# A change to a kernel

A Trainium2 kernel in Tile for eight cores. Each change is traced through the code before it is run; then its result is given, and at the end why.

## The inputs

From the reference program:

~~~python
D_MODEL = 2048
BATCH = 1
SEQ = 256
DEPTH = 2
CHUNK = 64
N_MIXERS = 2
N_A = (DEPTH + N_MIXERS - 1) // N_MIXERS
N_B = DEPTH // N_MIXERS
A_HEADS = 16
A_HEAD_DIM = D_MODEL // A_HEADS
A_LEFT_CHUNKS = 8
A_PAD = A_LEFT_CHUNKS * CHUNK
A_BAND = (A_LEFT_CHUNKS + 1) * CHUNK
A_REL_CLIP = 128
B_HEADS = 8
B_QK_DIM = D_MODEL // (2 * B_HEADS)
B_V_DIM = 2 * B_QK_DIM
Q_BLOCK = 128
T5_BUCKETS = 32
T5_MAX_DIST = 128
D_FF = 4 * D_MODEL
EPS = 1e-6
NEG_INF = -1e30
kernel_name = "hybrid_chunkband_diffattn_sqrelu_trunk"
_drawn_inputs = setup_float32
def setup_float32(seed: int = 0) -> dict:
    key = jax.random.key(0)
    ks = jax.random.split(key, 12)
    f32 = jnp.float32
    x = jax.random.normal(ks[0], (BATCH, SEQ, D_MODEL), f32)
    norm_g = 1.0 + 0.05 * jax.random.normal(ks[1], (DEPTH, 4, D_MODEL), f32)
    a_w_qkv = jax.random.normal(ks[2], (N_A, D_MODEL, 3 * D_MODEL), f32) * D_MODEL ** -0.5
    a_w_o = jax.random.normal(ks[3], (N_A, D_MODEL, D_MODEL), f32) * D_MODEL ** -0.5
    a_rel_bias = 0.5 * jax.random.normal(ks[4], (N_A, 2 * A_REL_CLIP + 1, A_HEADS), f32)
    b_w_qkv = jax.random.normal(ks[5], (N_B, D_MODEL, 3 * D_MODEL), f32) * D_MODEL ** -0.5
    b_w_o = jax.random.normal(ks[6], (N_B, D_MODEL, D_MODEL), f32) * D_MODEL ** -0.5
    b_lambda = 0.1 * jax.random.normal(ks[7], (N_B, 4, B_QK_DIM), f32)
    b_subln_g = 1.0 + 0.05 * jax.random.normal(ks[8], (N_B, B_V_DIM), f32)
    t5_bias = 0.5 * jax.random.normal(ks[9], (T5_BUCKETS, B_HEADS), f32)
    w_up = jax.random.normal(ks[10], (DEPTH, D_MODEL, D_FF), f32) * D_MODEL ** -0.5
    w_down = jax.random.normal(ks[11], (DEPTH, D_FF, D_MODEL), f32) * D_FF ** -0.5
    return {"x": x, "norm_g": norm_g, "a_w_qkv": a_w_qkv, "a_w_o": a_w_o,
            "a_rel_bias": a_rel_bias, "b_w_qkv": b_w_qkv, "b_w_o": b_w_o,
            "b_lambda": b_lambda, "b_subln_g": b_subln_g, "t5_bias": t5_bias,
            "w_up": w_up, "w_down": w_down}
def setup_float32(seed=0):
    import zlib
    import numpy as np
    out = dict(_drawn_inputs(seed))
    spreads = {}
    factors = {}
    for name, (base, spread) in spreads.items():
        noise = np.random.default_rng([zlib.crc32(name.encode()), seed]).standard_normal(out[name].shape)
        drawn = base * np.exp(spread * noise) if base else spread * noise
        out[name] = jnp.asarray(drawn.astype(out[name].dtype))
    for name, factor in factors.items():
        out[name] = (out[name] * factor).astype(out[name].dtype)
    return out
def setup_inputs():
    return {k: jnp.asarray(v).astype(jnp.bfloat16) for k, v in setup_float32(0).items()}
~~~

## The kernel

This version passes the check below.

~~~python
import math
import numpy as np
import concourse.bass as bass
from concourse import mybir
from concourse.masks import make_identity
F32 = mybir.dt.float32
BF = mybir.dt.bfloat16
ALU = mybir.AluOpType
ACT = mybir.ActivationFunctionType
AX = mybir.AxisListType
D = 2048
EPS = 1e-6
NEG = -1e30
GROUPS = [list(range(8))]
ALL = ("core_a", "core_b", "hbm")
T5_RUNS = [(0, 165, 15), (165, 192, 14), (192, 210, 13), (210, 224, 12), (224, 233, 11),
           (233, 240, 10), (240, 244, 9), (244, 248, 8), (248, 249, 7), (249, 250, 6),
           (250, 251, 5), (251, 252, 4), (252, 253, 3), (253, 254, 2), (254, 255, 1),
           (255, 256, 0), (256, 257, 17), (257, 258, 18), (258, 259, 19), (259, 260, 20),
           (260, 261, 21), (261, 262, 22), (262, 263, 23), (263, 267, 24), (267, 271, 25),
           (271, 278, 26), (278, 287, 27), (287, 301, 28), (301, 319, 29), (319, 346, 30),
           (346, 383, 31)]
def input_shard_spec():
    return {
        "a_w_o": (None, ALL, None),
        "b_w_o": (None, ALL, None),
        "a_rel_bias": (None, None, ALL),
        "t5_bias": (None, ALL),
        "w_up": (None, None, ALL),
        "w_down": (None, ALL, None),
    }
def kernel(tc, ins, outs):
    nc = tc.nc
    from contextlib import ExitStack
    with ExitStack() as es:
        _body(tc, nc, ins, outs, es)
def _body(tc, nc, ins, outs, es):
    out = outs[0]
    const = es.enter_context(tc.sbuf_pool(name="const", bufs=1))
    wpool = es.enter_context(tc.sbuf_pool(name="wts", bufs=1))
    work = es.enter_context(tc.sbuf_pool(name="work", bufs=2))
    dram = es.enter_context(tc.tile_pool(name="dram", bufs=1, space=bass.MemoryType.DRAM))
    psb = es.enter_context(tc.psum_pool(name="psb", bufs=4))
    psa = es.enter_context(tc.psum_pool(name="psa", bufs=2))
    psn = es.enter_context(tc.psum_pool(name="psn", bufs=2))
    nc.scalar.preload_act_table_set("natural_log_exp_and_others")
    xs = [work.tile([128, D], BF, tag="po", name=f"x_{h}") for h in range(2)]
    nc.sync.dma_start(out=xs[0][:, 0:1024], in_=ins["x"][0, 0:128, 0:1024])
    g_raw = const.tile([128, 128], BF, name="g_raw")
    nc.scalar.dma_start(out=g_raw[:], in_=ins["norm_g"].rearrange("l i (c p) -> (l i c) p", p=128))
    nc.scalar.dma_start(out=xs[0][:, 1024:2048], in_=ins["x"][0, 0:128, 1024:2048])
    rb = const.tile([1, 257, 2], BF, name="rb")
    nc.scalar.dma_start(out=rb[:], in_=ins["a_rel_bias"][:, :, :])
    pid = nc.sync.partition_id()
    inflight = []
    moved = [0]
    T_LOAD = 11.5
    def wload(dst, src, depth):
        i = nc.sync.dma_start(out=dst, in_=src)
        if len(inflight) >= depth:
            tc.add_manual_dep(i.ins, inflight[-depth].ins.name,
                              mybir.DependencyInfo(mybir.DependencyClass.Sync, mybir.DependencyReason.DATA),
                              reason="pace weight loads")
        inflight.append(i)
        moved[0] += 1
    def avail():
        return T_LOAD + 0.82 * moved[0] + 0.9
    wq, wv, wo, wu, wd, at = {}, {}, {}, {}, {}, {}
    x16 = []
    def load_attn(layer, depth):
        nm = "a" if layer == 0 else "b"
        src = ins[f"{nm}_w_qkv"][0].rearrange("(c p) (j n) -> p c j n", p=128, j=3)
        wq[layer], wv[layer] = [], []
        for i in range(4):
            t = wpool.tile([128, 4, 2, 256], BF, tag="wq", bufs=8, name=f"wq{layer}_{i}")
            for j in range(2):
                wload(t[:, :, j, :], src[:, 4 * i:4 * i + 4, j, bass.ds(pid * 256, 256)], depth)
            wq[layer].append(t)
            at["q", layer, i] = avail()
            if (layer, i) == (0, 2):
                nc.sync.dma_start(out=xs[1][:], in_=ins["x"][0, 128:256, :])
                moved[0] += 2
        for i in range(4):
            t = wpool.tile([128, 4, 256], BF, tag="wv", bufs=8, name=f"wv{layer}_{i}")
            wload(t[:], src[:, 4 * i:4 * i + 4, 2, bass.ds(pid * 256, 256)], depth)
            wv[layer].append(t)
            at["v", layer, i] = avail()
        for h in range(2 if layer == 0 else 0):
            t = work.tile([128, 256], BF, tag="x16", bufs=2, name=f"x16_{h}")
            nc.sync.dma_start(out=t[:], in_=ins["x"][0, bass.ds(pid * 16 + 128 * h, 16), :].rearrange(
                "t (b f) -> (t b) f", b=8))
            x16.append(t)
        t = wpool.tile([128, 2, D], BF, tag="wo", bufs=2, name=f"wo{layer}")
        for n in range(2):
            for k in range(2):
                wload(t[:, k, n * 1024:(n + 1) * 1024],
                      ins[f"{nm}_w_o"][0, k * 128:(k + 1) * 128, n * 1024:(n + 1) * 1024], depth)
        wo[layer] = t
        at["o", layer] = avail()
    def load_up(layer, i, depth):
        src = ins["w_up"][layer].rearrange("(c p) n -> p c n", p=128)
        t = wpool.tile([128, 16, 256], BF, tag="wm", bufs=8, name=f"wu{layer}_{i}")
        for j in range(4):
            wload(t[:, 4 * j:4 * j + 4, :], src[:, 4 * j:4 * j + 4, i * 256:(i + 1) * 256], depth)
        wu[layer, i] = t
        at["u", layer, i] = avail()
    def load_down(layer, i, depth):
        src = ins["w_down"][layer].rearrange("(k p) n -> p k n", p=128)
        t = wpool.tile([128, 8, 512], BF, tag="wm", bufs=8, name=f"wd{layer}_{i}")
        for j in range(4):
            wload(t[:, 2 * j:2 * j + 2, :], src[:, 2 * j:2 * j + 2, i * 512:(i + 1) * 512], depth)
        wd[layer, i] = t
        at["d", layer, i] = avail()
    load_attn(0, 5)
    idb = const.tile([128, 128], BF, name="idb")
    make_identity(nc, idb[:])
    flip = const.tile([128, 128], BF, name="flip")
    nc.gpsimd.memset(flip[:], 0.0)
    nc.gpsimd.affine_select(out=flip[:], in_=flip[:], compare_op=ALU.not_equal, fill=1.0,
                            base=-127, pattern=[[1, 128]], channel_multiplier=1)
    ones = const.tile([128, 128], BF, name="ones")
    nc.vector.memset(ones[:], 1.0 / D)
    onec = const.tile([128, 1], BF, name="onec")
    nc.vector.memset(onec[:], 1.0 / 256)
    one128 = const.tile([128, 128], F32, name="one128")
    nc.vector.memset(one128[:], 1.0)
    def gb(l, i):
        return gT[:, 4 * l + i, :].unsqueeze(2).broadcast_to([128, 16, 16])
    def bt(r):
        return r[:].unsqueeze(1).broadcast_to([128, 16, 16])
    epsc = const.tile([128, 1], F32, name="epsc")
    nc.vector.memset(epsc[:], EPS)
    def rsqrt(r, st):
        nc.scalar.activation(r, st, ACT.Ln, bias=epsc[:])
        nc.scalar.activation(r, r, ACT.Exp, scale=-0.5)
    sel8 = const.tile([128, 8, 128], BF, name="sel8")
    nc.vector.memset(sel8[:], 0.0)
    wz = const.tile([128, 512], BF, name="wz")
    nc.vector.memset(wz[:], 0.0)
    def keep_warm(n):
        for k in range(n):
            pw = psb.tile([128, 512], F32, tag="b", name="pw")
            nc.tensor.matmul(pw[:], lhsT=wz[:, 0:128], rhs=wz[:], start=True, stop=True)
    keep_warm(5)
    gp = psn.tile([128, 128], BF, tag="n", name="gp")
    nc.tensor.transpose(gp[:], g_raw[:], idb[:])
    gT = const.tile([128, 8, 16], F32, name="gT")
    nc.vector.tensor_copy(gT[:].rearrange("p a c -> p (a c)"), gp[:])
    def behind(i, j):
        tc.add_manual_dep(i.ins, j.ins.name,
                          mybir.DependencyInfo(mybir.DependencyClass.NoSync, mybir.DependencyReason.DATA),
                          reason="order")
    order = {}
    def first_norm(h):
        x = xs[h]
        yield (0.0, 0.0, 0, 9.5 + 9.0 * h)
        ya = [work.tile([128, 8, 128], BF, tag="ag", bufs=6, name="y0") for _ in range(2)]
        ss = work.tile([128, 2], F32, tag="ss", name="ss")
        for q in range(4):
            yield (0.26, 0.0, 0, 11.4 + 8.8 * h + 0.6 * (q // 2))
            pt = psb.tile([128, 4, 128], BF, tag="b", name="px")
            for k in range(4):
                c = 4 * q + k
                nc.tensor.transpose(pt[:, k, :], x[:, c * 128:(c + 1) * 128], idb[:])
            s = slice(4 * (q % 2), 4 * (q % 2) + 4)
            if q != 1:
                order["y0", h] = nc.vector.tensor_tensor(
                    out=ya[q // 2][:, s, :], in0=pt[:],
                    in1=gT[:, 0, 4 * q:4 * q + 4].unsqueeze(2).broadcast_to([128, 4, 128]), op=ALU.mult)
            else:
                for k in range(4):
                    i = nc.scalar.activation(ya[0][:, 4 + k, :], pt[:, k, :], ACT.Copy, scale=gT[:, 0, 4 + k:5 + k])
        for j in range(2):
            junk = work.tile([128, 1024], BF, tag="xn", bufs=1, name="junk")
            k = nc.scalar.activation(junk[:], x[:, j * 1024:(j + 1) * 1024], ACT.Square, accum_out=ss[:, j:j + 1])
            if j == 0:
                behind(k, i)
        r = work.tile([128, 1], F32, tag="r0", name="r0")
        nc.vector.tensor_tensor(out=r[:], in0=ss[:, 0:1], in1=ss[:, 1:2], op=ALU.add)
        nc.scalar.activation(r[:], r[:], ACT.Ln, bias=epsc[:], scale=1.0 / D)
        nc.scalar.activation(r[:], r[:], ACT.Exp, scale=-0.5)
        dg = work.tile([128, 128], F32, tag="dg", bufs=1, name="dg")
        nc.vector.tensor_scalar(dg[:], idb[:], r[:], None, op0=ALU.mult)
        R = work.tile([128, 8, 16], F32, tag="R", bufs=4, name="R")
        spawn(5 + h, spread(dg, R, h))
        return (lambda c: ya[c // 8][:, c % 8, :]), R
    def spread(dg, R, h):
        yield (0.3, 0.0, 0, 16.5 + 9.5 * h)
        pr = psn.tile([128, 128], F32, tag="n", name="pr")
        nc.tensor.matmul(pr[:], lhsT=one128[:], rhs=dg[:], start=True, stop=True)
        nc.vector.tensor_copy(R[:].rearrange("p r t -> p (r t)"), pr[:])
    res, msq, U = [None] * 2, [None] * 2, [None] * 2
    def residual(h):
        yield (0.13, 0.0, 2.6, 26.0 + 1.5 * h)
        px = psn.tile([128, 2, 16, 8], BF, tag="n", name="px16")
        for e in range(2):
            nc.tensor.transpose(px[:, e].rearrange("p t b -> p (t b)"), x16[h][:, e * 128:(e + 1) * 128], idb[:])
        t = const.tile([128, 16, 16], F32, name=f"res{h}")
        nc.vector.tensor_copy(t[:].rearrange("p (b e) t -> p e t b", e=2), px[:])
        res[h] = t
        sq = work.tile([128, 16, 16], BF, tag="sq", bufs=1, name="sq")
        nc.vector.tensor_tensor(out=sq[:], in0=t[:], in1=t[:], op=ALU.mult)
        yield (0.42, 1.2, 2.6, 0)
        st = psn.tile([128, 16], F32, tag="n", name="st0")
        for c in range(16):
            nc.tensor.matmul(st[:], lhsT=ones[:], rhs=sq[:, c, :], start=(c == 0), stop=(c == 15))
        m = const.tile([128, 3, 16], F32, name=f"msq{h}")
        nc.vector.tensor_copy(m[:, 2, :], st[:])
        msq[h] = m
        set_u(h, 0, 2)
    def set_u(h, l, i):
        u = const.tile([128, 16, 16], F32, name=f"U{h}_{l}_{i}", tag=f"U{h}")
        nc.vector.tensor_tensor(out=u[:], in0=res[h][:], in1=gb(l, i), op=ALU.mult)
        U[h] = u
    def gather(src, r, h):
        dst = [work.tile([128, 8, 8, 16], BF, tag="ag", bufs=6, name="ag") for _ in range(2)]
        R = work.tile([128, 8, 16], F32, tag="R", bufs=4, name="R")
        with tc.collective(replica_groups=GROUPS, shared_outs=[d[:] for d in dst] + [R[:]], sems=3,
                           stream=f"g{h}") as cc:
            n = [cc.remote_dma_broadcast_einops(
                dst[j][:].rearrange("p r c t -> p r (c t)"), src[j][:].rearrange("p c t -> p (c t)"),
                remote_sem=cc.sems[j], repeat="R p f -> S p R f") for j in range(2)]
            n.append(cc.remote_dma_broadcast_einops(R[:], r[:], remote_sem=cc.sems[2], repeat="R p f -> S p R f"))
            for j, d in enumerate(dst + [R]):
                cc.wait_inc(cc.sems[j], n[j], acquire=[d[:]], expected_ns=2000)
        return (lambda c: dst[c // 8][:, :, c % 8, :]), R
    def exchange(po, h):
        dst = [work.tile([128, 1536], BF, tag="rxa", name="rxa"), work.tile([128, 512], BF, tag="rxb", name="rxb")]
        with tc.collective(replica_groups=GROUPS, shared_outs=[d[:] for d in dst], sems=2, stream=f"a{h}") as cc:
            n = [0, 0]
            for lo, hi in ((0, 1024), (1024, 1536), (1536, 2048)):
                j, off = (1, 1536) if lo == 1536 else (0, 0)
                n[j] += cc.remote_dma_broadcast_einops(
                    dst[j][:, lo - off:hi - off], po[:, lo:hi],
                    remote_sem=cc.sems[j], rearrange="R (S t) f -> S (R t) f")
            for j in range(2):
                cc.wait_inc(cc.sems[j], n[j], acquire=[dst[j][:]], expected_ns=2000)
        return dst
    def add_norm(rx, h, l, gi, nxt, after, lat):
        yst = psn.tile([128, 19, 16], F32, tag="n", name="y")
        y, st = yst[:, 0:16, :], yst[:, 16:19, :]
        yg = work.tile([128, 16, 16], F32, tag="yg", name="yg")
        S = work.tile([128, 3, 16, 16], BF, tag="S", name="S")
        V = work.tile([128, 16, 16], F32, tag="V", name="V")
        for j, (a, b) in enumerate(((0, 12), (12, 16))):
            s = slice(a, b)
            shape = [128, b - a, 16]
            yield (0.028 * (b - a), lat if j == 0 else 2.1 - lat / 3, 0, 0)
            for c in range(a, b):
                nc.tensor.matmul(y[:, c, :], lhsT=rx[j][:, (c - a) * 128:(c - a + 1) * 128], rhs=sel[:],
                                 start=True, stop=True)
            nc.scalar.activation(S[:, 0, s, :], y[:, s, :], ACT.Square)
            nc.vector.tensor_tensor(out=yg[:, s, :], in0=y[:, s, :],
                                    in1=gT[:, 4 * l + gi, s].unsqueeze(2).broadcast_to(shape), op=ALU.mult)
            if nxt:
                nc.vector.scalar_tensor_tensor(out=S[:, 1, s, :], in0=res[h][:, s, :], scalar=2.0, in1=yg[:, s, :],
                                               op0=ALU.mult, op1=ALU.mult)
                nc.vector.tensor_tensor(out=S[:, 2, s, :], in0=yg[:, s, :], in1=yg[:, s, :], op=ALU.mult)
                nc.vector.tensor_tensor(out=V[:, s, :], in0=yg[:, s, :],
                                        in1=gT[:, 4 * nxt[0] + nxt[1], s].unsqueeze(2).broadcast_to(shape),
                                        op=ALU.mult)
        yield (0.42, 1.2, 0, 0)
        for c in range(16):
            nc.tensor.matmul(st[:, 0:3, :], lhsT=ones[:], rhs=S[:, :, c, :], start=(c == 0), stop=(c == 15))
        r1 = work.tile([128, 2, 16], F32, tag="r1", name="r1")
        nc.scalar.activation(r1[:, 1, :], st[:, 0, :], ACT.Ln, bias=epsc[:])
        nc.scalar.activation(r1[:, 0, :], r1[:, 1, :], ACT.Exp, scale=-0.5)
        r1b = r1[:, 0, :].unsqueeze(1).broadcast_to([128, 16, 16])
        out_y = None
        if nxt:
            nc.scalar.activation(r1[:, 1, :], r1[:, 1, :], ACT.Exp, scale=-1.0)
            m = msq[h]
            m1 = nc.vector.tensor_tensor(out=m[:, 0:2, :], in0=st[:, 1:3, :], in1=r1[:], op=ALU.mult)
            q = work.tile([128, 16], F32, tag="q", name="q")
            nc.vector.tensor_reduce(out=q[:], in_=m[:].rearrange("p k t -> p t k"), axis=AX.X, op=ALU.add)
            last = nc.vector.tensor_scalar(m[:, 2, :], q[:], 0.0, None, op0=ALU.max)
            r2 = work.tile([128, 16], F32, tag="r2", name="r2")
            rsqrt(r2[:], m[:, 2, :])
            behind(m1, nc.vector.tensor_tensor(out=V[:], in0=V[:], in1=r1b, op=ALU.mult))
            hg = []
            for j in range(2):
                t = work.tile([128, 8, 16], BF, tag="hg", bufs=4, name="hg")
                s = slice(8 * j, 8 * j + 8)
                nc.vector.tensor_tensor(out=t[:], in0=V[:, s, :], in1=U[h][:, s, :], op=ALU.add)
                hg.append(t)
            out_y = gather(hg, r2, h)
        def update():
            i = nc.vector.tensor_tensor(out=yg[:], in0=yg[:], in1=r1b, op=ALU.mult)
            if nxt:
                behind(i, last)
            nc.vector.tensor_tensor(out=res[h][:], in0=res[h][:], in1=yg[:], op=ALU.add)
            if after:
                set_u(h, *after)
        return out_y, update
    use = {}
    def used(kind, l, i):
        use[kind, l, i] = use.get((kind, l, i), 0) + 1
        if l == 0 and use[kind, l, i] == 2:
            (load_up if kind == "u" else load_down)(1, i, 3)
    for i in range(4):
        load_up(0, i, 4)
    for i in range(4):
        load_down(0, i, 3)
    load_attn(1, 3)
    kT = [const.tile([128, 2, 256], BF, name=f"kT{l}") for l in range(2)]
    vv = [const.tile([128, 2, 256], BF, name=f"vv{l}") for l in range(2)]
    def qk(y, l, h, lat, update):
        yT, R = y
        pq = psb.tile([128, 4, 128], F32, tag="b", name="pq")
        for c in range(16):
            if c == 8 and l:
                update()
            yield (0.27, lat if c == 0 else 0.3 if c == 8 and l else 0.0, 3, at["q", l, c // 4] if l == 0 else 0)
            for m in range(4):
                nc.tensor.matmul(pq[:, m, :], lhsT=wq[l][c // 4][:, c % 4, m // 2, (m % 2) * 128:(m % 2 + 1) * 128],
                                 rhs=yT(c), start=(c == 0 and m == 0), stop=(c == 15 and m == 3),
                                 skip_group_check=True)
        qT = work.tile([128, 2, 128], BF, tag="qT", name="qT")
        rt = R[:].rearrange("p r t -> p (r t)")
        for m in range(2):
            nc.vector.scalar_tensor_tensor(out=qT[:, m, :], in0=pq[:, m, :], scalar=128 ** -0.5, in1=rt,
                                           op0=ALU.mult, op1=ALU.mult)
            nc.vector.tensor_tensor(out=kT[l][:, m, h * 128:(h + 1) * 128], in0=pq[:, 2 + m, :], in1=rt, op=ALU.mult)
        spawn(7 + 2 * l + h, values(y, l, h))
        return qT
    def values(y, l, h):
        yT, R = y
        pv = psb.tile([128, 2, 128], F32, tag="b", name="pv")
        for c in range(16):
            if c % 2 == 0:
                yield (0.27, 0.0, 2.5, at["v", l, c // 4] if l == 0 else 0)
            for m in range(2):
                nc.tensor.matmul(pv[:, m, :], lhsT=wv[l][c // 4][:, c % 4, m * 128:(m + 1) * 128],
                                 rhs=yT(c), start=(c == 0 and m == 0), stop=(c == 15 and m == 1),
                                 skip_group_check=True)
        vT = work.tile([128, 2, 128], BF, tag="vT", name="vT")
        nc.vector.tensor_tensor(out=vT[:], in0=pv[:],
                                in1=R[:].rearrange("p r t -> p (r t)").unsqueeze(1).broadcast_to([128, 2, 128]),
                                op=ALU.mult)
        yield (0.13, 1.0, 1, 0)
        pt = psa.tile([128, 256], BF, tag="a", name="vt")
        for m in range(2):
            nc.tensor.transpose(pt[:, m * 128:(m + 1) * 128], vT[:, m, :], idb[:])
        nc.scalar.activation(vv[l][:, h, :], pt[:], ACT.Copy)
    def softmax(qT, l, h):
        nk = 128 * (h + 1)
        ps = psa.tile([128, 2, 256], F32, tag="a", name="ps")
        yield (0.3 + 0.2 * h, 1.3, 1, 0)
        for m in range(2):
            mm = [(flip[:], tb[:, m if l == 0 else 2, 256 - nk:]), (qT[:, m, :], kT[l][:, m, :nk])]
            for i, (a, b) in enumerate(mm[::-1] if (l, h) == (0, 0) else mm):
                nc.tensor.matmul(ps[:, m, :nk], lhsT=a, rhs=b, start=(i == 0), stop=(i == 1))
        nm = work.tile([128, 2], F32, tag="nm", name="nm")
        p = work.tile([128, 2, 256], BF, tag="p", name="p")
        sm = work.tile([128, 2], F32, tag="sm", name="sm")
        ri = work.tile([128, 2], F32, tag="ri", name="ri")
        for m in range(2):
            nc.vector.tensor_reduce(out=nm[:, m:m + 1], in_=ps[:, m, :nk], axis=AX.X, op=ALU.max, negate=True)
            nc.scalar.activation(p[:, m, :nk], ps[:, m, :nk], ACT.Exp, bias=nm[:, m:m + 1],
                                 accum_out=sm[:, m:m + 1])
        for m in range(2):
            nc.vector.reciprocal(ri[:, m:m + 1], sm[:, m:m + 1])
        return p, ri, nk
    def attn_a(qT, l, h):
        p, ri, nk = yield from softmax(qT, l, h)
        for m in range(2):
            nc.vector.tensor_scalar(p[:, m, :nk], p[:, m, :nk], ri[:, m:m + 1], None, op0=ALU.mult)
        pT = work.tile([128, 2, 2, 128], BF, tag="pT", name="pT")
        pt = psa.tile([128, 2, 2, 128], BF, tag="a", name="pt")
        for m in range(2):
            yield (0.07 * (h + 1), 2.2 + 0.5 * h if m == 0 else 0.7, 1, 0)
            for k in range(h + 1):
                nc.tensor.transpose(pt[:, m, k, :], p[:, m, k * 128:(k + 1) * 128], idb[:])
            if m == 0:
                nc.vector.tensor_copy(pT[:, m, :h + 1, :], pt[:, m, :h + 1, :])
            else:
                nc.scalar.activation(pT[:, m, :h + 1, :], pt[:, m, :h + 1, :], ACT.Copy)
        po = psa.tile([128, 2, 128], F32, tag="a", name="po")
        oT = work.tile([128, 2, 128], BF, tag="oT", name="oT")
        yield (0.14 * (h + 1), 0.75, 1, 0, 7 + h)
        for m in range(2):
            for k in range(h + 1):
                nc.tensor.matmul(po[:, m, :], lhsT=vv[l][:, k, m * 128:(m + 1) * 128], rhs=pT[:, m, k, :],
                                 start=(k == 0), stop=(k == h))
        nc.scalar.activation(oT[:], po[:], ACT.Copy)
        return oT, None
    def attn_b(qT, l, h):
        p, ri, nk = yield from softmax(qT, l, h)
        c1 = work.tile([128, 1], F32, tag="c1", name="c1")
        nc.vector.tensor_tensor(out=c1[:], in0=ri[:, 1:2], in1=lamn[:], op=ALU.mult)
        nc.vector.tensor_scalar(p[:, 1, :nk], p[:, 1, :nk], c1[:], None, op0=ALU.mult)
        a = work.tile([128, 256], BF, tag="pa", name="a")
        nc.vector.scalar_tensor_tensor(out=a[:, :nk], in0=p[:, 0, :nk], scalar=ri[:, 0:1], in1=p[:, 1, :nk],
                                       op0=ALU.mult, op1=ALU.add)
        yield (0.07 * (h + 1), 3.0 + 0.6 * h, 1, 0)
        pt = psa.tile([128, 2, 128], BF, tag="a", name="pt")
        for k in range(h + 1):
            nc.tensor.transpose(pt[:, k, :], a[:, k * 128:(k + 1) * 128], idb[:])
        pT = work.tile([128, 2, 128], BF, tag="pT", name="pT")
        nc.vector.tensor_copy(pT[:, :h + 1, :], pt[:, :h + 1, :])
        yield (0.14 * (h + 1), 0.75, 1, 0, 9 + h)
        po = psa.tile([128, 2, 128], F32, tag="a", name="po")
        for e in range(2):
            for k in range(h + 1):
                nc.tensor.matmul(po[:, e, :], lhsT=vv[l][:, k, e * 128:(e + 1) * 128], rhs=pT[:, k, :],
                                 start=(k == 0), stop=(k == h))
        oT = work.tile([128, 2, 128], BF, tag="oT", name="oT")
        nc.vector.tensor_scalar(oT[:, 0, :], po[:, 0, :], sg[:, 0:1], None, op0=ALU.mult)
        nc.scalar.activation(oT[:, 1, :], po[:, 1, :], ACT.Copy, scale=sg[:, 1:2])
        sq = work.tile([128, 2, 128], BF, tag="osq", name="osq")
        nc.scalar.activation(sq[:], po[:], ACT.Square)
        def scale():
            st = psa.tile([128, 1], F32, tag="a", name="ost")
            for e in range(2):
                nc.tensor.matmul(st[:], lhsT=sq[:, e, :], rhs=onec[:], start=(e == 0), stop=(e == 1))
            r = work.tile([128, 1], F32, tag="or", name="or")
            rsqrt(r[:], st[:])
            return r
        return oT, scale
    def rows_out(lhs, w, nk, scale, l, h, lat, prio, nb):
        po = work.tile([128, D], BF, tag="po", name="po_s")
        for n, (lo, hi) in enumerate(((0, 512), (512, 1024), (1024, 1536), (1536, 1792), (1792, 2048))):
            pp = psb.tile([128, hi - lo], F32, tag="b", name="pp")
            nt = lo // 512
            for k in range(nk):
                if k % 2 == 0:
                    yield (0.53 * (hi - lo) / 512, lat if (n, k) == (0, 0) else 0.0, prio, nb(nt))
                nc.tensor.matmul(pp[:], lhsT=lhs(k), rhs=w(k, nt)[:, lo - nt * 512:hi - nt * 512],
                                 start=(k == 0), stop=(k == nk - 1))
            if n == 0 and scale is not None:
                scale = scale()
            if nk == 8 and n != 3:
                used("d", l, nt)
            if n % 2 == 1:
                nc.scalar.activation(po[:, lo:hi], pp[:], ACT.Copy, scale=1.0 if scale is None else scale[:])
            elif scale is None:
                nc.vector.tensor_copy(po[:, lo:hi], pp[:])
            else:
                nc.vector.tensor_scalar(po[:, lo:hi], pp[:], scale[:], None, op0=ALU.mult)
        return exchange(po, h)
    LAT_AG = 4.3
    def up(y, l, h, update):
        yT, R = y
        hT = work.tile([128, 8, 128], BF, tag="hT", name="hT")
        for b in range(4):
            pu = psb.tile([128, 2, 128], F32, tag="b", name="pu")
            for m in range(2):
                for c in range(16):
                    if c % 8 == 0:
                        if (b, m) == (1, 0) and c == 0:
                            update()
                            if l == 1:
                                spawn(11 + h, res_rows(h))
                        yield (0.53, LAT_AG if (b, m, c) == (0, 0, 0) else 0.25 if (b, m, c) == (0, 0, 8) else 0.0, 3, at["u", l, b] if l == 0 else 0)
                    nc.tensor.matmul(pu[:, m, :], lhsT=wu[l, b][:, c, m * 128:(m + 1) * 128],
                                     rhs=yT(c), start=(c == 0), stop=(c == 15))
            used("u", l, b)
            t = work.tile([128, 2, 128], F32, tag="relu", name="relu")
            nc.vector.scalar_tensor_tensor(
                out=t[:], in0=pu[:], scalar=0.0,
                in1=R[:].rearrange("p r t -> p (r t)").unsqueeze(1).broadcast_to([128, 2, 128]),
                op0=ALU.max, op1=ALU.mult)
            nc.scalar.activation(hT[:, 2 * b:2 * b + 2, :], t[:], ACT.Square)
        return hT
    same = const.tile([128, 128], F32, name="same")
    idf = const.tile([128, 128], F32, name="idf")
    g_rows = const.tile([128, 256], BF, name="g_rows")
    def rows_tables():
        yield (0.0, 0.0, 2.6, 88.0)
        flat = sel8[:].rearrange("p b j -> p (b j)")
        nc.vector.tensor_copy(bass.AP(flat.tensor, flat.offset, [list(flat.ap[0]), [129, 8], [8, 16]]),
                              sel[:].unsqueeze(1).broadcast_to([128, 8, 16]))
        nc.vector.tensor_copy(idf[:], idb[:])
        w = const.tile([128, 16], F32, name="same_w")
        nc.vector.tensor_reduce(out=w[:], in_=idb[:].rearrange("p (t b) -> p t b", b=8), axis=AX.X, op=ALU.add)
        nc.vector.tensor_scalar(same[:].rearrange("p (t b) -> p t b", b=8), w[:].unsqueeze(2).broadcast_to([128, 16, 8]),
                                1.0 / D, None, op0=ALU.mult)
        gx = work.tile([128, 2, 16, 8], BF, tag="sq", bufs=1, name="gx")
        nc.vector.tensor_copy(gx[:], gT[:, 7, :].rearrange("p (b e) -> p e b", e=2).unsqueeze(2).broadcast_to(
            [128, 2, 16, 8]))
        yield (0.14, 1.0, 2.6, 0)
        pg = psb.tile([128, 2, 128], BF, tag="b", name="pg")
        for e in range(2):
            nc.tensor.transpose(pg[:, e, :], gx[:, e].rearrange("p t b -> p (t b)"), idb[:])
        nc.vector.tensor_copy(g_rows[:], pg[:].rearrange("p e f -> p (e f)"))
    def res_rows(h):
        rx = work.tile([128, 2, 16, 8], F32, tag="yg", name="resx")
        nc.vector.tensor_copy(rx[:], res[h][:].rearrange("p (b e) t -> p e t b", e=2))
        yield (0.5, 0.6, 2.6, 0)
        pr = psb.tile([128, 2, 128], F32, tag="b", name="prr")
        for e in range(2):
            nc.tensor.transpose(pr[:, e, :], rx[:, e].rearrange("p t b -> p (t b)"), idf[:])
        t = work.tile([128, 256], F32, tag="V", name="res_rows")
        nc.vector.tensor_copy(t[:], pr[:].rearrange("p e f -> p (e f)"))
        res_rows_t[h] = t
    res_rows_t = [None] * 2
    def finish(rx, h, lat):
        y = psn.tile([128, 260], F32, tag="n", name="yf")
        for j, (a, b) in enumerate(((0, 6), (6, 8))):
            yield (0.14 * (b - a), lat if j == 0 else 2.1 - lat / 3, 0, 0)
            for k in range(a, b):
                nc.tensor.matmul(y[:, 0:256], lhsT=sel8[:, k, :], rhs=rx[j][:, (k - a) * 256:(k - a + 1) * 256],
                                 start=(k == 0), stop=(k == 7))
        ss = work.tile([128, 1], F32, tag="ss1", name="ss1")
        junk = work.tile([128, 256], BF, tag="sq", bufs=1, name="junk1")
        nc.scalar.activation(junk[:], y[:, 0:256], ACT.Square, accum_out=ss[:])
        yg = work.tile([128, 256], F32, tag="yg", name="ygf")
        nc.vector.tensor_tensor(out=yg[:], in0=y[:, 0:256], in1=g_rows[:], op=ALU.mult)
        yield (0.1, 0.7, 0, 0)
        nc.tensor.matmul(y[:, 256:257], lhsT=same[:], rhs=ss[:], start=True, stop=True)
        r = work.tile([128, 1], F32, tag="or", name="rf")
        rsqrt(r[:], y[:, 256:257])
        fin = work.tile([128, 256], BF, tag="fin", name="fin")
        nc.vector.scalar_tensor_tensor(out=fin[:], in0=yg[:], scalar=r[:], in1=res_rows_t[h][:], op0=ALU.mult, op1=ALU.add)
        o = work.tile([128, 8, 256], BF, tag="po", name="o")
        with tc.collective(replica_groups=GROUPS, shared_outs=[o[:]], sems=1, stream=f"g{h}") as cc:
            n = cc.remote_dma_broadcast_einops(o[:], fin[:], remote_sem=cc.sems[0], repeat="R p f -> S p R f")
            cc.wait_inc(cc.sems[0], n, acquire=[o[:]], expected_ns=2000)
        nc.sync.dma_start(
            out=out[0, h * 128:(h + 1) * 128, :].rearrange("(R t) (b f) -> (t b) R f", R=8, b=8), in_=o[:])
    def half(h):
        yT = yield from first_norm(h)
        update = None
        for l in range(2):
            qT = yield from qk(yT, l, h, LAT_AG if l else 0.8, update)
            oT, r = yield from (attn_a if l == 0 else attn_b)(qT, l, h)
            rx = yield from rows_out(lambda k: oT[:, k, :], lambda k, n: wo[l][:, k, n * 512:(n + 1) * 512],
                                     2, r, l, h, 0.66, 2, lambda n: at["o", l] if l == 0 else 0)
            yT, update = yield from add_norm(rx, h, l, 1, (l, 2), (1, 0) if l == 0 else None, 2.8)
            hT = yield from up(yT, l, h, update)
            rx = yield from rows_out(lambda k: hT[:, k, :], lambda k, n: wd[l, n][:, k, :],
                                     8, None, l, h, 0.0, 3, lambda n: at["d", l, n] if l == 0 else 0)
            if l == 0:
                yT, update = yield from add_norm(rx, h, l, 3, (1, 0), (1, 2), 0.6)
        yield from finish(rx, h, 0.6)
    NE = 384
    hot_np = np.zeros((32, NE), np.float32)
    for a, b, k in T5_RUNS:
        hot_np[k, a:b] = 1.0
    hot_d = nc.inline_tensor(hot_np, name="t5_hot")
    hot = const.tile([32, NE], BF, name="hot")
    nc.gpsimd.dma_start(hot[:], hot_d[:])
    t5 = const.tile([32, 1], BF, name="t5")
    nc.gpsimd.dma_start(out=t5[:], in_=ins["t5_bias"][:, :])
    lam_init = 0.8 - 0.6 * math.exp(-0.3)
    lm = const.tile([1, 4, 128], BF, name="lm")
    nc.gpsimd.dma_start(out=lm[:], in_=ins["b_lambda"][0:1, :, :])
    sg_raw = const.tile([2, 128], BF, name="sg_raw")
    nc.gpsimd.dma_start(out=sg_raw[:], in_=ins["b_subln_g"].rearrange("o (e p) -> (o e) p", p=128))
    ea = work.tile([1, 3, NE], BF, tag="rxa", name="ea")
    nc.vector.memset(ea[:], 0.0)
    def toeplitz(a, b):
        for i in range(a, b):
            e = ea[:, i, :]
            nc.gpsimd.dma_start(out=tb[:, i, :], in_=bass.AP(e.tensor, e.offset, [list(e.ap[0]), [1, 128], [1, 256]]))
        nc.gpsimd.memset(tb[64:128, a:b, 192:256], NEG)
    sel = const.tile([128, 16], BF, name="sel")
    tb = const.tile([128, 3, 256], BF, name="tb")
    lamn = const.tile([128, 1], F32, name="lamn")
    sg = const.tile([128, 2], F32, name="sg")
    def tables():
        yield (0.0, 0, 1, 14.0)
        behind(nc.vector.tensor_copy(ea[:, 0:2, 0:128], rb[:, 0:1, :].rearrange("o j i -> o i j").broadcast_to([1, 2, 128])),
               order["y0", 0])
        nc.vector.tensor_copy(ea[:, 0:2, 128:383], rb[:, 1:256, :].rearrange("o j i -> o i j"))
        toeplitz(0, 2)
        yield (0.3, 0, 1, 17.0)
        pe = psa.tile([1, NE], F32, tag="a", name="pe")
        nc.tensor.matmul(pe[:], lhsT=t5[:], rhs=hot[:], start=True, stop=True)
        nc.vector.tensor_copy(ea[:, 2, :], pe[:])
        toeplitz(2, 3)
        yield (0.0, 0, 1, 27.0)
        selw = const.tile([128, 16], F32, name="selw")
        behind(nc.vector.tensor_reduce(out=selw[:], in_=idb[:].rearrange("p (r t) -> p t r", r=8), axis=AX.X,
                                       op=ALU.add), order["y0", 1])
        nc.vector.tensor_copy(sel[:], selw[:])
        yield (0.0, 0, 1, 58.0)
        lp = const.tile([1, 2, 128], F32, name="lp")
        behind(nc.vector.tensor_tensor(out=lp[:], in0=lm[:, 0::2, :], in1=lm[:, 1::2, :], op=ALU.mult), order["y0", 1])
        ls = const.tile([1, 2], F32, name="ls")
        nc.vector.tensor_reduce(out=ls[:], in_=lp[:], axis=AX.X, op=ALU.add)
        le = const.tile([1, 2], F32, name="le")
        nc.scalar.activation(le[:], ls[:], ACT.Exp)
        lneg = const.tile([1, 1], F32, name="lneg")
        nc.vector.scalar_tensor_tensor(out=lneg[:], in0=le[:, 1:2], scalar=-lam_init, in1=le[:, 0:1],
                                       op0=ALU.add, op1=ALU.subtract)
        yield (0.2, 1.5, 1, 0)
        plam = psa.tile([128, 1], F32, tag="a", name="plam")
        nc.tensor.matmul(plam[:], lhsT=one128[0:1, :], rhs=lneg[:], start=True, stop=True)
        nc.vector.tensor_copy(lamn[:], plam[:])
        yield (0.1, 0, 1, 0)
        psg = psa.tile([128, 2], BF, tag="a", name="psg")
        nc.tensor.transpose(psg[:], sg_raw[:], idb[:2, :2])
        nc.vector.tensor_scalar(sg[:], psg[:], 1.0 - lam_init, None, op0=ALU.mult)
    with tc.manual_schedule(engines={mybir.EngineType.PE}):
        now = 9.5
        live = {0: half(0), 1: half(1), 2: residual(0), 3: residual(1), 4: tables(), 13: rows_tables()}
        head, stage = {}, dict.fromkeys(live, 0)
        def advance(g):
            try:
                cost, lat, prio, nb, *dep = next(live[g])
                stage[g] += g in head and prio != head[g][2]
                head[g] = (max(now + lat, nb), cost, prio, dep)
            except StopIteration:
                del live[g]
        def spawn(g, gen):
            live[g] = gen
            stage[g] = 0
            advance(g)
        for g in list(live):
            advance(g)
        while live:
            free = [g for g in live if not any(d in live for d in head[g][3])]
            wait = min(head[g][0] for g in free) - now
            if wait > 0.9 and now > 30:
                keep_warm(min(8, int(wait * 2.0)))
            now = max(now, now + wait)
            g = min((g for g in free if head[g][0] <= now), key=lambda g: (head[g][2], stage[g], g))
            now += head[g][1]
            advance(g)
~~~

## The check

Each version is built for the chip and then run in the instruction-level simulator with its race detector on. The run must end, and the outputs must be finite and agree with the reference within bounds. A version can fail by a data race, a semaphore race, a deadlock, NaN or inf, wrong values, a read of memory that it has not written, or a refusal by the build. The simulator fills memory that was never written with NaN and refuses most reads of bytes that still belong to an earlier tile. Tile gives a tile its slot at its first write; tiles of one tag take their slots in the order in which the code first writes them, while other ready work may be reordered; a deadlock over slots is found when the kernel is built.

## Change 1, to the kernel above

~~~diff
--- before.py
+++ after.py
@@ -270,24 +270,21 @@
         if nxt:
             nc.scalar.activation(r1[:, 1, :], r1[:, 1, :], ACT.Exp, scale=-1.0)
             m = msq[h]
-            m1 = nc.vector.tensor_tensor(out=m[:, 0:2, :], in0=st[:, 1:3, :], in1=r1[:], op=ALU.mult)
+            yield (0.0, 0.75, 0, 0)
+            nc.vector.tensor_tensor(out=V[:], in0=V[:], in1=r1b, op=ALU.mult)
+            nc.vector.tensor_tensor(out=m[:, 0:2, :], in0=st[:, 1:3, :], in1=r1[:], op=ALU.mult)
             q = work.tile([128, 16], F32, tag="q", name="q")
+            hg = [work.tile([128, 8, 16], BF, tag="hg", bufs=4, name="hg") for _ in range(2)]
+            nc.vector.tensor_tensor(out=hg[0][:], in0=V[:, 0:8, :], in1=U[h][:, 0:8, :], op=ALU.add)
             nc.vector.tensor_reduce(out=q[:], in_=m[:].rearrange("p k t -> p t k"), axis=AX.X, op=ALU.add)
-            last = nc.vector.tensor_scalar(m[:, 2, :], q[:], 0.0, None, op0=ALU.max)
+            nc.vector.tensor_tensor(out=hg[1][:], in0=V[:, 8:16, :], in1=U[h][:, 8:16, :], op=ALU.add)
+            nc.vector.tensor_scalar(m[:, 2, :], q[:], 0.0, None, op0=ALU.max)
+            yield (0.0, 1.2, 0, 0)
             r2 = work.tile([128, 16], F32, tag="r2", name="r2")
             rsqrt(r2[:], m[:, 2, :])
-            behind(m1, nc.vector.tensor_tensor(out=V[:], in0=V[:], in1=r1b, op=ALU.mult))
-            hg = []
-            for j in range(2):
-                t = work.tile([128, 8, 16], BF, tag="hg", bufs=4, name="hg")
-                s = slice(8 * j, 8 * j + 8)
-                nc.vector.tensor_tensor(out=t[:], in0=V[:, s, :], in1=U[h][:, s, :], op=ALU.add)
-                hg.append(t)
             out_y = gather(hg, r2, h)
         def update():
-            i = nc.vector.tensor_tensor(out=yg[:], in0=yg[:], in1=r1b, op=ALU.mult)
-            if nxt:
-                behind(i, last)
+            nc.vector.tensor_tensor(out=yg[:], in0=yg[:], in1=r1b, op=ALU.mult)
             nc.vector.tensor_tensor(out=res[h][:], in0=res[h][:], in1=yg[:], op=ALU.add)
             if after:
                 set_u(h, *after)
@@ -344,40 +341,39 @@
         nc.scalar.activation(vv[l][:, h, :], pt[:], ACT.Copy)
     def softmax(qT, l, h):
         nk = 128 * (h + 1)
-        ps = psa.tile([128, 2, 256], F32, tag="a", name="ps")
-        yield (0.3 + 0.2 * h, 1.3, 1, 0)
-        for m in range(2):
-            mm = [(flip[:], tb[:, m if l == 0 else 2, 256 - nk:]), (qT[:, m, :], kT[l][:, m, :nk])]
-            for i, (a, b) in enumerate(mm[::-1] if (l, h) == (0, 0) else mm):
-                nc.tensor.matmul(ps[:, m, :nk], lhsT=a, rhs=b, start=(i == 0), stop=(i == 1))
         nm = work.tile([128, 2], F32, tag="nm", name="nm")
         p = work.tile([128, 2, 256], BF, tag="p", name="p")
         sm = work.tile([128, 2], F32, tag="sm", name="sm")
         ri = work.tile([128, 2], F32, tag="ri", name="ri")
         for m in range(2):
-            nc.vector.tensor_reduce(out=nm[:, m:m + 1], in_=ps[:, m, :nk], axis=AX.X, op=ALU.max, negate=True)
-            nc.scalar.activation(p[:, m, :nk], ps[:, m, :nk], ACT.Exp, bias=nm[:, m:m + 1],
-                                 accum_out=sm[:, m:m + 1])
+            yield (0.15 + 0.1 * h, 0.95 if m == 0 else 0.25, 1, 0)
+            ps = psa.tile([128, 256], F32, tag="a", name="ps")
+            mm = [(flip[:], tb[:, m if l == 0 else 2, 256 - nk:]), (qT[:, m, :], kT[l][:, m, :nk])]
+            for i, (a, b) in enumerate(mm[::-1] if (l, h) == (0, 0) else mm):
+                nc.tensor.matmul(ps[:, :nk], lhsT=a, rhs=b, start=(i == 0), stop=(i == 1))
+            nc.vector.tensor_reduce(out=nm[:, m:m + 1], in_=ps[:, :nk], axis=AX.X, op=ALU.max, negate=True)
+            nc.scalar.activation(p[:, m, :nk], ps[:, :nk], ACT.Exp, bias=nm[:, m:m + 1], accum_out=sm[:, m:m + 1])
         for m in range(2):
+            yield (0.0, 0.45 + 0.2 * h, 1, 0)
             nc.vector.reciprocal(ri[:, m:m + 1], sm[:, m:m + 1])
+            if l == 0:
+                nc.vector.tensor_scalar(p[:, m, :nk], p[:, m, :nk], ri[:, m:m + 1], None, op0=ALU.mult)
         return p, ri, nk
     def attn_a(qT, l, h):
         p, ri, nk = yield from softmax(qT, l, h)
+        pT = work.tile([128, 2, 2, 128], BF, tag="pT", name="pT")
         for m in range(2):
-            nc.vector.tensor_scalar(p[:, m, :nk], p[:, m, :nk], ri[:, m:m + 1], None, op0=ALU.mult)
-        pT = work.tile([128, 2, 2, 128], BF, tag="pT", name="pT")
-        pt = psa.tile([128, 2, 2, 128], BF, tag="a", name="pt")
-        for m in range(2):
-            yield (0.07 * (h + 1), 2.2 + 0.5 * h if m == 0 else 0.7, 1, 0)
+            yield (0.07 * (h + 1), 0.15 if m == 0 else 0.4, 1, 0)
+            pt = psa.tile([128, 2, 128], BF, tag="a", name="pt")
             for k in range(h + 1):
-                nc.tensor.transpose(pt[:, m, k, :], p[:, m, k * 128:(k + 1) * 128], idb[:])
+                nc.tensor.transpose(pt[:, k, :], p[:, m, k * 128:(k + 1) * 128], idb[:])
             if m == 0:
-                nc.vector.tensor_copy(pT[:, m, :h + 1, :], pt[:, m, :h + 1, :])
+                nc.vector.tensor_copy(pT[:, m, :h + 1, :], pt[:, :h + 1, :])
             else:
-                nc.scalar.activation(pT[:, m, :h + 1, :], pt[:, m, :h + 1, :], ACT.Copy)
+                nc.scalar.activation(pT[:, m, :h + 1, :], pt[:, :h + 1, :], ACT.Copy)
         po = psa.tile([128, 2, 128], F32, tag="a", name="po")
         oT = work.tile([128, 2, 128], BF, tag="oT", name="oT")
-        yield (0.14 * (h + 1), 0.75, 1, 0, 7 + h)
+        yield (0.14 * (h + 1), 0.7, 1, 0, 7 + h)
         for m in range(2):
             for k in range(h + 1):
                 nc.tensor.matmul(po[:, m, :], lhsT=vv[l][:, k, m * 128:(m + 1) * 128], rhs=pT[:, m, k, :],
@@ -392,23 +388,26 @@
         a = work.tile([128, 256], BF, tag="pa", name="a")
         nc.vector.scalar_tensor_tensor(out=a[:, :nk], in0=p[:, 0, :nk], scalar=ri[:, 0:1], in1=p[:, 1, :nk],
                                        op0=ALU.mult, op1=ALU.add)
-        yield (0.07 * (h + 1), 3.0 + 0.6 * h, 1, 0)
+        yield (0.07 * (h + 1), 0.65 + 0.15 * h, 1, 0)
         pt = psa.tile([128, 2, 128], BF, tag="a", name="pt")
         for k in range(h + 1):
             nc.tensor.transpose(pt[:, k, :], a[:, k * 128:(k + 1) * 128], idb[:])
         pT = work.tile([128, 2, 128], BF, tag="pT", name="pT")
         nc.vector.tensor_copy(pT[:, :h + 1, :], pt[:, :h + 1, :])
         yield (0.14 * (h + 1), 0.75, 1, 0, 9 + h)
-        po = psa.tile([128, 2, 128], F32, tag="a", name="po")
+        oT = work.tile([128, 2, 128], BF, tag="oT", name="oT")
+        sq = work.tile([128, 2, 128], BF, tag="osq", name="osq")
         for e in range(2):
+            po = psa.tile([128, 128], F32, tag="a", name="po")
             for k in range(h + 1):
-                nc.tensor.matmul(po[:, e, :], lhsT=vv[l][:, k, e * 128:(e + 1) * 128], rhs=pT[:, k, :],
+                nc.tensor.matmul(po[:], lhsT=vv[l][:, k, e * 128:(e + 1) * 128], rhs=pT[:, k, :],
                                  start=(k == 0), stop=(k == h))
-        oT = work.tile([128, 2, 128], BF, tag="oT", name="oT")
-        nc.vector.tensor_scalar(oT[:, 0, :], po[:, 0, :], sg[:, 0:1], None, op0=ALU.mult)
-        nc.scalar.activation(oT[:, 1, :], po[:, 1, :], ACT.Copy, scale=sg[:, 1:2])
-        sq = work.tile([128, 2, 128], BF, tag="osq", name="osq")
-        nc.scalar.activation(sq[:], po[:], ACT.Square)
+            if e == 0:
+                nc.vector.tensor_scalar(oT[:, 0, :], po[:], sg[:, 0:1], None, op0=ALU.mult)
+                nc.scalar.activation(sq[:, 0, :], po[:], ACT.Square)
+            else:
+                nc.scalar.activation(oT[:, 1, :], po[:], ACT.Copy, scale=sg[:, 1:2])
+                nc.scalar.activation(sq[:, 1, :], po[:], ACT.Square)
         def scale():
             st = psa.tile([128, 1], F32, tag="a", name="ost")
             for e in range(2):
@@ -438,7 +437,7 @@
             else:
                 nc.vector.tensor_scalar(po[:, lo:hi], pp[:], scale[:], None, op0=ALU.mult)
         return exchange(po, h)
-    LAT_AG = 4.3
+    LAT_AG = 2.35
     def up(y, l, h, update):
         yT, R = y
         hT = work.tile([128, 8, 128], BF, tag="hT", name="hT")
@@ -592,7 +591,7 @@
         psg = psa.tile([128, 2], BF, tag="a", name="psg")
         nc.tensor.transpose(psg[:], sg_raw[:], idb[:2, :2])
         nc.vector.tensor_scalar(sg[:], psg[:], 1.0 - lam_init, None, op0=ALU.mult)
-    with tc.manual_schedule(engines={mybir.EngineType.PE}):
+    with tc.manual_schedule(engines={mybir.EngineType.PE, mybir.EngineType.DVE, mybir.EngineType.Activation}):
         now = 9.5
         live = {0: half(0), 1: half(1), 2: residual(0), 3: residual(1), 4: tables(), 13: rows_tables()}
         head, stage = {}, dict.fromkeys(live, 0)
@@ -612,8 +611,8 @@
         while live:
             free = [g for g in live if not any(d in live for d in head[g][3])]
             wait = min(head[g][0] for g in free) - now
-            if wait > 0.9 and now > 30:
-                keep_warm(min(8, int(wait * 2.0)))
+            if wait > 0.5 and now > 30:
+                keep_warm(min(8, int(wait * 1.8)))
             now = max(now, now + wait)
             g = min((g for g in free if head[g][0] <= now), key=lambda g: (head[g][2], stage[g], g))
             now += head[g][1]
~~~

### Trace

1. The hunks, in order.
- `add_norm`: two new yields. `V` is scaled before the `m[:, 0:2, :]` product, `hg` (work, bufs=4) is interleaved with the `q` reduction, and the names `m1` and `last` go together with their `behind` calls. `yst` (psn) stays live over one more yield.
- `update`: its `behind` is gone.
- `softmax`: `ps` shrinks to [128, 256] F32 per m (psa, bufs=2). Yields come per m and before each reciprocal, and the layer-0 scaling moves in here.
- `attn_a`: `pt` is now per m.
- `attn_b`: `po` is per e, and `sq` is written in two parts.
- `LAT_AG` and the `keep_warm` numbers change.
- `manual_schedule` now also covers DVE and Activation.

2. Names. Does anything still read `m1`, `last` or the old `i`? `update` now has `nc.vector.tensor_tensor(out=yg[:]...` with no assignment, and `behind` remains only in `first_norm` and `tables`. No stale name is left.

3. Arithmetic of `add_norm`. `m[:, 0:2, :]` reads `st[:, 1:3, :]` and both rows of `r1`, and ScalarE writes those rows before the yield. `V` is multiplied by `r1b`, then both `hg` halves read it: 0:8 and 8:16. `q` sums the two new rows and the old `m[:, 2, :]`, and only afterwards is row 2 overwritten. `r2` follows. The values are unchanged.

4. Arithmetic of attention. For l=0, `p[:, m, :nk]` is scaled in `softmax` and no longer in `attn_a`: once. For l=1 the `if l == 0` skips it, and `attn_b` applies `c1` and `ri[:, 0:1]` as before. `pt[:, :h + 1, :]` matches what the transposes write: h=0 one block, h=1 two. `sq[:, 0, :]` and `sq[:, 1, :]` are both written before `scale()` reads them. `ps` takes start on i=0 and stop on i=1 in its own tile. Each matmul output is at most 1 KiB, inside a 2 KiB bank.

5. Operands. ScalarE and VectorE both read `po` at e=0. The Trainium skill's PSUM page makes simultaneous reads of one bank and quadrant an error, but Tile orders same-bank pairs within a tensor. The new VectorE reads take one PSUM tensor each; `st` with `r1` is PSUM plus SBUF. These are legal.

6. The engine set is the large change. DVE and ACT now keep code order, so a manual dependency pointing at a later instruction of the same engine would be a cycle. The old `behind(m1, V...)` was exactly that; it is gone, and `V` now comes first. The remaining ones point backward. `behind(k, i)` in `first_norm` names an activation from q=1. `order["y0", 0]` is set at about 11.7, before `tables` at 14.0; `order["y0", 1]` is set near 20.5, before 27 and 58. No cycle through edges.

7. With code order on three engines, a stall needs a tag whose tiles live in code order exceed `bufs`. psa: `vt`, `ps`, `pt`, `po`, `ost`, `pe`, `plam` and `psg` are each written and read inside one step, so one is live at a time. psb: `pq`, `pv`, `pu` and `pp` cross yields. `values` is spawned after the `pq` reads, and `attn` waits for groups 7+h or 9+h before its `po`, so each half holds one: two of four, plus a transient `pw`, `prr` or `pg`. psn: `yst` is held across yields by each half, two at most. `pr`, `px16` and `st0` belong to the time before 30, and `finish` starts only after its own half's `add_norm`.

8. Work tags at bufs=2: `yg` and `r1` live until `update()`, which runs in `up` at b=1 or in `qk` at c=8, before the same half's next `add_norm`. `res_rows` takes `yg` after `update()`, and its transposes, at prio 2.6, beat the prio-3 rows. `V` under `res_rows_t` pairs half 0's rows with half 1's `V`: two. `p`, `ri`, `qT`, `pT`, `oT` and `osq` are one per half. `U{h}` is rewritten only in `update()`, after `hg` has read it.

9. Tags with bufs=1: `dg`, `xn`, `sq`. `dg`: `spread` for half 0 runs at 16.76, and half 1 writes `dg` near 21.5. `xn` is written by ACT alone. `sq` is the doubtful one: `residual(0)` writes it in one step and PE reads it in the next. Can `residual(1)` write in between?

10. The schedule by hand. Half 0's `qk` ends at 22.32; `values` 7 then runs, with `softmax` m=0 ending at 23.55 and m=1 at 23.97. Zero-cost reciprocal steps follow at 24.51 and 25.05. The `values` loop ends at 24.78, the first `pt` at 25.39, the `vt` step at 26.06, `spread` for half 1 at 26.36, the second `pt` at 26.43. `residual(0)` then runs 26.43 to 26.56 and its second step is ready at 27.76. Half 1's c4, c5 and c6 bring 27.37, and half 0's `po` brings 27.51. `residual(1)`, ready at 27.5, goes first. So yes: `sq` for half 1 precedes the half-0 `st0` matmuls in code order, and DVE stops there until PE reads the old `sq`.

11. Does PE reach those matmuls? Between them, from 27.64 to 27.91, lie only half 1's c=7 matmuls. They read `wq[0][1]` and `ya[0][:, 7, :]`, written by ACT long before, into a `pq` already held. `st0` needs a psn slot; `px16` of half 0 was released by a DVE copy that stands before the stalled write, as is the copy from half 1's `px`. Nothing on PE before `st0` waits for DVE work behind the stalled `sq`. The wait ends and DVE continues; the order inverts, without a cycle.

12. Later `sq` users: `gx` at 88 is read one step later at prio 2.6, and `junk1` comes only in `finish`, at the end of layer 1. No second inversion is apparent.

13. Reads before writes under the shorter latencies: `lamn` and `sg` come from `tables` at 58 to 60. Half 0's layer-0 down weights end at 53.4 in the model, and the remaining matmuls, `add_norm` and a 16-step `qk` follow, so `attn_b` is past that. `sel` (27.1) precedes `add_norm`; `tb[:, 0:2]` (14.0) precedes `softmax`. `wu[1, b]` needs half 1's layer-0 `used`; the `stage` key favours the half that is behind, and the new yields keep prio 0 or 1, so stage counts do not change.

14. The collectives keep their streams, counts and sources: `hg` and `r2` are complete before `gather` reads them, by tracked dependency. Which engine carries `wait_inc` is not printed.

15. Weighing. The riskiest access is the single-slot `sq` write of `residual(1)` on a now in-order DVE; it closes because only c=7's matmuls, `rhs=yT(c)`, stand before `rhs=sq[:, c, :]` on PE. What remains is a hand-run schedule that may be off by a step somewhere later, where a deadlock would be the failure. The forecast is a pass.

Verdict before the run: it passes the check (chance of passing: 83 in 100).

### Result

The version passed the check.

## Why change 1 passed

A near version deadlocked:

~~~text
concourse.bass_interp.DeadlockException: Deadlock detected!
Tile wu1_0_1202 (needed by I-1203, InstDMACopy from kernel.py::59) is waiting for a slot of tag 'wm' of pool 'wts' (bufs=8); all of that tag's slots are held by wd0_0_211, wd0_1_216, wd0_2_221, wd0_3_226, wu0_0_191, wu0_1_196, wu0_2_201, wu0_3_206.
If the tiles on a line above must be live at the same time, raise bufs= for their tag or give some of them another tag.
Core 0, ins I-785, InstTensorTensor from kernel.py::273 deadlocked waiting for instruction I-792, InstTensorTensor from kernel.py::279 to start in instruction I-785
[cut]
~~~

From that version to this one (the hunks that bear on the fault; 6 others are left out):

~~~diff
--- before.py
+++ after.py
@@ -271,22 +271,19 @@
             nc.scalar.activation(r1[:, 1, :], r1[:, 1, :], ACT.Exp, scale=-1.0)
             m = msq[h]
-            m1 = nc.vector.tensor_tensor(out=m[:, 0:2, :], in0=st[:, 1:3, :], in1=r1[:], op=ALU.mult)
+            yield (0.0, 0.75, 0, 0)
+            nc.vector.tensor_tensor(out=V[:], in0=V[:], in1=r1b, op=ALU.mult)
+            nc.vector.tensor_tensor(out=m[:, 0:2, :], in0=st[:, 1:3, :], in1=r1[:], op=ALU.mult)
             q = work.tile([128, 16], F32, tag="q", name="q")
+            hg = [work.tile([128, 8, 16], BF, tag="hg", bufs=4, name="hg") for _ in range(2)]
+            nc.vector.tensor_tensor(out=hg[0][:], in0=V[:, 0:8, :], in1=U[h][:, 0:8, :], op=ALU.add)
             nc.vector.tensor_reduce(out=q[:], in_=m[:].rearrange("p k t -> p t k"), axis=AX.X, op=ALU.add)
-            last = nc.vector.tensor_scalar(m[:, 2, :], q[:], 0.0, None, op0=ALU.max)
+            nc.vector.tensor_tensor(out=hg[1][:], in0=V[:, 8:16, :], in1=U[h][:, 8:16, :], op=ALU.add)
+            nc.vector.tensor_scalar(m[:, 2, :], q[:], 0.0, None, op0=ALU.max)
+            yield (0.0, 1.2, 0, 0)
             r2 = work.tile([128, 16], F32, tag="r2", name="r2")
             rsqrt(r2[:], m[:, 2, :])
-            behind(m1, nc.vector.tensor_tensor(out=V[:], in0=V[:], in1=r1b, op=ALU.mult))
-            hg = []
-            for j in range(2):
-                t = work.tile([128, 8, 16], BF, tag="hg", bufs=4, name="hg")
-                s = slice(8 * j, 8 * j + 8)
-                nc.vector.tensor_tensor(out=t[:], in0=V[:, s, :], in1=U[h][:, s, :], op=ALU.add)
-                hg.append(t)
             out_y = gather(hg, r2, h)
         def update():
-            i = nc.vector.tensor_tensor(out=yg[:], in0=yg[:], in1=r1b, op=ALU.mult)
-            if nxt:
-                behind(i, last)
+            nc.vector.tensor_tensor(out=yg[:], in0=yg[:], in1=r1b, op=ALU.mult)
             nc.vector.tensor_tensor(out=res[h][:], in0=res[h][:], in1=yg[:], op=ALU.add)
             if after:
~~~

The place that could most easily have broken is the order of the `V` scaling and the `m[:, 0:2, :]` product in `add_norm`, once `manual_schedule` holds DVE to code order.

`behind(i, j)` makes `i` wait for `j`. In the near version `behind(m1, nc.vector.tensor_tensor(out=V[:], ...))` made `m1` wait for an instruction written after it. The `manual_schedule` line is not among the hunks printed as bearing on the fault, and the starting kernel passes with the same edge while it holds only PE, so the near version also holds DVE. The message gives the wait, and code order closes the cycle: I-785 (an InstTensorTensor, `m1`) waits for I-792 (the `V` product) to start, and I-792 stands behind I-785 on the same in-order engine. The line about `wu1_0_1202` and tag 'wm' is likely downstream: the layer-0 tiles stay held because the work that reads them never finishes.

The passing version writes the `V` product first and drops `behind`, so code order gives what the edge demanded. In the starting kernel only PE was held, so DVE work could be reordered to put the `V` product first.

The rule comes from the code and the message: on an engine held to code order, a dependency on a later instruction of that engine is a cycle. No skill page is needed. The near version ended in the deadlock, so none of its outputs was compared.

On a chip. No chip run of this version is shown, and a pass in the simulator leaves that open.

The trace in hindsight. Step 6 decided it: it names "exactly that" edge as a cycle and notes that it is gone; the remaining `behind` calls do point backward.

One detail of step 7 is false: `st0` of `residual(1)` does not fall before 30. It is ready at 28.84, but half 0's output rows at prio 2 hold PE from 28.33 to 30.45, so it runs from 30.45 to 30.87. The step's conclusion stands, because the first `yst` matmuls are ready only at 33.25. Recounted: the `qk` end at 22.32, `residual(1)` at 27.51 to 27.64, one `c` step before `st0` at 27.91, and 53.4 for the down weights all hold.

The pass settles step 10's doubt for the checker: the inverted order on the one-slot `sq` stalls DVE but forms no cycle. It also settles step 15's doubt about a later slot.

On step 14's "not printed": by default `cc.wait_inc` itself executes nothing and holds no engine; later accesses to the `acquire=` buffers wait for the count.

To carry over. When a change puts another engine under `manual_schedule`, check every manual dependency between two instructions of that engine: the one waited for must already stand earlier in the code. Then check single-slot tags for a rewrite placed before the old tile's reader.
